# A change to a kernel

A Trainium2 kernel in Tile for eight cores. Each change is traced through the code before it is run; then its result is given, and at the end why.

## The inputs

From the reference program:

~~~python
D_MODEL = 1024
BATCH = 1
SEQ = 512
DEPTH = 2
GRID_W = 64
QBLOCK = 128
NORM_EPS = 1e-6
ROPE_THETA = 10000.0
NEG_INF = -1e30
MLA_HEADS = 8
MLA_Q_RANK = 384
MLA_KV_RANK = 256
MLA_NOPE = 64
MLA_ROPE = 32
MLA_V = 64
DIL_PAIRS = ((128, 1), (512, 4), (2048, 16))
DIL_HALF = 64
DIL_SLOTS = 4
DIL_GROUPS = len(DIL_PAIRS)
DIL_HEADS = DIL_SLOTS * DIL_GROUPS
DIL_HEAD_DIM = 64
GQA_HEADS = 16
GQA_KV_HEADS = 4
GQA_HEAD_DIM = 64
FFN_HIDDEN = -(-8 * D_MODEL // (3 * 256)) * 256
IN_A = MLA_Q_RANK + MLA_KV_RANK + MLA_ROPE
IN_B = 3 * DIL_HEADS * DIL_HEAD_DIM
MIX_IN = IN_A + IN_B
MIX_OUT = MLA_HEADS * MLA_V + DIL_SLOTS * DIL_HEAD_DIM
N_EVEN = (DEPTH + 1) // 2
N_ODD = DEPTH // 2
kernel_name = "hybrid_mla_dilated_axial_gqa_encoder"
_drawn_inputs = setup_float32
def setup_float32(seed: int = 0) -> dict:
    key = jax.random.key(0)
    ks = jax.random.split(key, 18)
    f32 = jnp.float32
    def w(k, shape, fan_in):
        return jax.random.normal(k, shape, f32) * fan_in ** -0.5
    def gain(k, shape):
        return 1.0 + 0.02 * jax.random.normal(k, shape, f32)
    ne, no = N_EVEN, N_ODD
    return {
        "x": jax.random.normal(ks[0], (BATCH, SEQ, D_MODEL), f32),
        "mix_norm_ab": gain(ks[1], (ne, D_MODEL)),
        "w_in_ab": w(ks[2], (ne, D_MODEL, MIX_IN), D_MODEL),
        "mla_q_norm": gain(ks[3], (ne, MLA_Q_RANK)),
        "mla_kv_norm": gain(ks[4], (ne, MLA_KV_RANK)),
        "mla_w_uq": w(ks[5], (ne, MLA_Q_RANK, MLA_HEADS, MLA_NOPE + MLA_ROPE), MLA_Q_RANK),
        "mla_w_ukv": w(ks[6], (ne, MLA_KV_RANK, MLA_HEADS, MLA_NOPE + MLA_V), MLA_KV_RANK),
        "w_out_ab": w(ks[7], (ne, MIX_OUT, D_MODEL), MIX_OUT),
        "mix_norm_c": gain(ks[8], (no, D_MODEL)),
        "gqa_w_q": w(ks[9], (no, D_MODEL, GQA_HEADS * GQA_HEAD_DIM), D_MODEL),
        "gqa_w_kv": w(ks[10], (no, D_MODEL, 2 * GQA_KV_HEADS * GQA_HEAD_DIM), D_MODEL),
        "gqa_q_norm": gain(ks[11], (no, GQA_HEAD_DIM)),
        "gqa_k_norm": gain(ks[12], (no, GQA_HEAD_DIM)),
        "gqa_w_o": w(ks[13], (no, GQA_HEADS * GQA_HEAD_DIM, D_MODEL), GQA_HEADS * GQA_HEAD_DIM),
        "ffn_norm": gain(ks[14], (DEPTH, D_MODEL)),
        "ffn_w_in": w(ks[15], (DEPTH, D_MODEL, 2 * FFN_HIDDEN), D_MODEL),
        "ffn_w_out": w(ks[16], (DEPTH, FFN_HIDDEN, D_MODEL), FFN_HIDDEN),
        "final_norm": gain(ks[17], (D_MODEL,)),
    }
def setup_float32(seed=0):
    import zlib
    import numpy as np
    out = dict(_drawn_inputs(seed))
    spreads = {}
    factors = {'mix_norm_ab': 8.0,
     'mla_q_norm': 8.0,
     'mla_kv_norm': 8.0,
     'mix_norm_c': 8.0,
     'gqa_q_norm': 8.0,
     'gqa_k_norm': 8.0,
     'ffn_norm': 2.682,
     'final_norm': 2.87}
    for name, (base, spread) in spreads.items():
        noise = np.random.default_rng([zlib.crc32(name.encode()), seed]).standard_normal(out[name].shape)
        drawn = base * np.exp(spread * noise) if base else spread * noise
        out[name] = __import__('jax').numpy.asarray(drawn.astype(out[name].dtype))
    for name, factor in factors.items():
        out[name] = (out[name] * factor).astype(out[name].dtype)
    return out
def setup_inputs():
    return {k: jnp.asarray(v).astype(jnp.bfloat16) for k, v in setup_float32(0).items()}
~~~

## The kernel

This version passes the check below. Parts that the changes do not touch are left out, as marked.

~~~python
import numpy as np
import ml_dtypes
from concourse import bass, mybir
A = mybir.ActivationFunctionType
OP = mybir.AluOpType
AX = mybir.AxisListType
BF = mybir.dt.bfloat16
F16 = mybir.dt.float16
F32 = mybir.dt.float32
FR = mybir.dt.float32r
GROUP = [list(range(8))]
EPS = 1e-6
HID = 352
FFN = 2816
def input_shard_spec():
    return {}
def _mask_bias():
    t = np.zeros((8, 128, 2, 1024), np.float32)
    slopes = np.exp2(-8.0 * np.arange(1, 13) / 12)
    a = np.arange(256)
    for c in range(8):
        slot, par = c // 2, c % 2
        own, oth = 2 * a + par, 2 * a + 1 - par
        blocks = []
        for g, dil, keys in ((0, 1, own), (0, 1, oth), (1, 4, own), (2, 16, own)):
            d = np.abs(own[:, None] - keys[None, :])
            ok = (d % dil == 0) & (d // dil <= 64)
            blocks.append(np.where(ok, -slopes[g * 4 + slot] * d, -1e30))
        t[c] = np.concatenate(blocks, 1).reshape(2, 128, 1024).transpose(1, 0, 2)
    return t
def _angles(pos, dim):
    f = 10000.0 ** (-np.arange(0, dim, 2, dtype=np.float32) / np.float32(dim))
    ang = pos.astype(np.float32)[:, None] * f[None, :].astype(np.float32)
    return np.cos(ang).T, np.sin(ang).T
def _rope_local():
    c, s = _angles(np.arange(512), 32)
    t = np.zeros((8, 128, 64), np.float32)
    for core in range(8):
        sl = slice(core * 64, core * 64 + 64)
        t[core, 64:80], t[core, 80:96] = c[:, sl], c[:, sl]
        t[core, 96:112], t[core, 112:128] = -s[:, sl], s[:, sl]
    return t
def _rope_axial():
    tok = np.arange(512)
    cr, sr = _angles(tok // 64, 32)
    cc, sc = _angles(tok % 64, 32)
    cos = np.concatenate([cr, cr, cc, cc], 0)
    sin = np.concatenate([-sr, sr, -sc, sc], 0)
    sin = sin.reshape(2, 2, 16, 512)[:, ::-1].reshape(64, 512)
    return np.stack([np.concatenate([cos, cos], 0), np.concatenate([sin, sin], 0)], 1).astype(np.float32)
def _swap_matrix():
    m = np.zeros((128, 128), np.float32)
    for i in range(128):
        m[i ^ 16, i] = 1.0
    return m
def kernel(tc, ins, outs):
    nc = tc.nc
    V, S, G, T = nc.vector, nc.scalar, nc.gpsimd, nc.tensor
    bdt = ml_dtypes.bfloat16
    c_ident = nc.inline_tensor(np.eye(128, dtype=np.float32).astype(bdt), name="c_ident")
    c_swap = nc.inline_tensor(_swap_matrix().astype(bdt), name="c_swap")
    c_bias = nc.inline_tensor(_mask_bias(), name="c_bias")
    c_rope = nc.inline_tensor(_rope_local(), name="c_rope")
    c_axial = nc.inline_tensor(_rope_axial(), name="c_axial")
    x_d = ins["x"][0]
    def dma(out, in_, eng=None):
        return (eng or nc.sync).dma_start(out=out, in_=in_)
    from contextlib import ExitStack
    ET = mybir.EngineType
    DEP = mybir.DependencyInfo(mybir.DependencyClass.Sync, mybir.DependencyReason.DATA)
    def gate(d, on):
        if on is not None:
            tc.add_manual_dep(d.ins, on.ins.name, DEP, reason="dma pacing")
        return d
    with tc.sbuf_pool(name="cst", bufs=1) as cp, tc.sbuf_pool(name="wts", bufs=1) as wp, tc.sbuf_pool(
        name="act", bufs=1
    ) as ap, tc.sbuf_pool(name="wrk", bufs=2) as kp, tc.psum_pool(name="ps", bufs=1) as pp, ExitStack() as later:
        later.enter_context(tc.manual_schedule(engines={ET.PE, ET.Activation, ET.DVE, ET.SP}))
        l0_stack = ExitStack()
        zp = l0_stack.enter_context(tc.sbuf_pool(name="l0", bufs=1))
        def ps(name="ps", n=512, dt=F32, tag="ps", bufs=8):
            return pp.tile([128, n], dt, name=name, tag=tag, bufs=bufs)
        w_ab = ins["w_in_ab"][0]
        w_a = zp.tile([128, 8, 768], BF, name="w_a")
        def load_wa(i, n):
            dma(w_a[:, i : i + n, 0:672], w_ab[i * 128 : (i + n) * 128, 0:672].rearrange("(k p) n -> p k n", p=128))
        load_wa(0, 2)
        pid = nc.sync.partition_id()
        half = pid // 2
        par = pid % 2
        gn = cp.tile([16, 128], BF, name="gn")
        gn2 = cp.tile([48, 128], BF, name="gn2")
        identb = cp.tile([128, 128], BF, name="identb")
        dma(identb[:], c_ident[:, :], S)
        for r, n, src in (
            (0, 8, ins["mix_norm_ab"][0]),
            (8, 3, ins["mla_q_norm"][0]),
            (11, 2, ins["mla_kv_norm"][0]),
        ):
            dma(gn[r : r + n, :], src.rearrange("(k p) -> k p", p=128), S)
        S.preload_act_table_set("natural_log_exp_and_others")
        xl = zp.tile([64, 1024], BF, name="xl")
        dma(xl[:], x_d[bass.ds(pid * 64, 64), :])
        xt = []
        x4t = zp.tile([128, 4, 1024], BF, name="x4t", tag="xb")
        xv = x_d.rearrange("(a two) d -> two a d", two=2)
        for t in range(4):
            x_t = x4t[:, t, :]
            pr = par if t < 2 else 1 - par
            r0 = (t % 2) * 128
            dma(x_t, xv[bass.ds(pr, 1), r0 : r0 + 128, :].rearrange("o a d -> (o a) d"))
            xt.append(x_t)
        for i in (2, 4, 6):
            load_wa(i, 2)
        w_d = zp.tile([128, 8, 9, 64], BF, name="w_d")
        def load_wd(i):
            which, g = ((0, 0), (0, 1), (0, 2), (1, 1), (1, 2), (1, 0), (2, 0), (2, 1), (2, 2))[i]
            src = w_ab[:, bass.ds(672 + which * 768 + g * 256 + half * 64, 64)]
            dma(w_d[:, :, i, :], src.rearrange("(k p) n -> p k n", p=128))
        rope = cp.tile([128, 64], F32, name="rope")
        w_ukv = zp.tile([128, 2, 8, 128], BF, name="w_ukv")
        w_uq = zp.tile([128, 3, 8, 128], BF, name="w_uq")
        for i in range(4):
            load_wd(i)
        dma(rope[:], c_rope[bass.ds(pid, 1), :, :].rearrange("o p f -> (o p) f"))
        dma(w_ukv[:], ins["mla_w_ukv"][0].rearrange("(k p) h n -> p k h n", p=128))
        for i in range(4, 6):
            load_wd(i)
        for k in range(3):
            dma(w_uq[:, k, :, 0:96], ins["mla_w_uq"][0][k * 128 : k * 128 + 128])
        for i in range(6, 9):
            load_wd(i)
        for r, n, src in (
            (0, 8, ins["mix_norm_c"][0]),
            (8, 8, ins["ffn_norm"][0]),
            (16, 8, ins["ffn_norm"][1]),
            (24, 8, ins["final_norm"][:]),
        ):
            dma(gn2[r : r + n, :], src.rearrange("(k p) -> k p", p=128))
        for r, nm in ((32, "gqa_q_norm"), (33, "gqa_k_norm")):
            for e in range(2):
                dma(gn2[r : r + 1, e * 64 : e * 64 + 64], ins[nm][0].rearrange("(o p) -> o p", o=1))
        w_o = wp.tile([128, 8, 1024], BF, name="w_o", tag="w_o")
        axial = wp.tile([128, 2, 512], F32, name="axial")
        w_q = wp.tile([128, 8, 128], BF, name="w_q")
        w_k = wp.tile([128, 8, 64], BF, name="w_k")
        w_v = wp.tile([128, 8, 64], BF, name="w_v")
        swapm = cp.tile([128, 128], BF, name="swapm")
        def load_late(on):
            gate(dma(swapm[:], c_swap[:, :]), on)
            load_ffn_in(w_fi, 0, (0,))
            dma(axial[:], c_axial[:, :, :])
            dma(w_k[:], ins["gqa_w_kv"][0][:, bass.ds(half * 64, 64)].rearrange("(k p) n -> p k n", p=128))
            dma(w_q[:], ins["gqa_w_q"][0][:, bass.ds(pid * 128, 128)].rearrange("(k p) n -> p k n", p=128))
            dma(w_v[:], ins["gqa_w_kv"][0][:, bass.ds(256 + half * 64, 64)].rearrange("(k p) n -> p k n", p=128))
        def load_ffn_in(w, l, gus=range(2), on=None):
            for gu in gus:
                src = ins["ffn_w_in"][l][:, bass.ds(gu * FFN + pid * HID, HID)]
                gate(dma(w[:, :, gu, :], src.rearrange("(k p) n -> p k n", p=128)), on)
        def load_ffn_out(w, l, rr, on=None):
            r0, r1 = rr[0] * HID, rr[-1] * HID + HID
            src = ins["ffn_w_out"][l][r0:r1, 0:512].rearrange("(r h) n -> h r n", h=HID)
            for j in range(2):
                gate(dma(w[:, rr[0] : rr[-1] + 1, j, :], src[j * 128 : j * 128 + 128]), on if j == 0 else None)
            dma(w[0:96, rr[0] : rr[-1] + 1, 2, :], src[256:352])
        def load_ffn_part(w, l):
            dma(w[:, 0:2, :], ins["ffn_w_out"][l][bass.ds(pid * HID, 256), 512:1024].rearrange("(j p) n -> p j n", p=128))
            dma(w[0:96, 2, :], ins["ffn_w_out"][l][bass.ds(pid * HID + 256, 96), 512:1024])
        w_fi = wp.tile([128, 8, 2, HID], BF, name="w_fi", tag="w_fi")
        identf = cp.tile([128, 128], F32, name="identf")
        ident16 = cp.tile([128, 128], F16, name="ident16")
        onesb = cp.tile([128, 128], BF, name="onesb")
        V.memset(onesb[:], 1.0)
        onesf = cp.tile([128, 128], F32, name="onesf")
        V.memset(onesf[:], 1.0)
        onr = cp.tile([128, 128], FR, name="onr")
        V.tensor_copy(onr[:], onesf[:])
        onmean = cp.tile([128, 128], BF, name="onmean")
        V.memset(onmean[:], 1.0 / 1024)
        blk = cp.tile([128, 128], BF, name="blk")
        V.memset(blk[:], 0.0)
        V.memset(blk[0:64, 0:64], 1.0 / 64)
        V.memset(blk[64:128, 64:128], 1.0 / 64)
        r64 = cp.tile([128, 128], BF, name="r64")
        V.memset(r64[:], 1.0 / 64)
        on64 = cp.tile([64, 128], BF, name="on64")
        V.memset(on64[:], 1.0 / 64)
        eps1 = cp.tile([128, 1], F32, name="eps1")
        V.memset(eps1[:], EPS)
        zrow = cp.tile([1, 512], BF, name="zrow")
# ... lines 191 to 193 left out
        Vd = zp.tile([128, 8, 65], F16, name="Vd")
        V.memset(Vd[:, :, 64:65], 1.0)
        Vm = ap.tile([128, 4, 65], F16, name="Vm")
        G.memset(Vm[:, :, 64:65], 1.0)
        Vg = ap.tile([128, 4, 65], F16, name="Vg")
        G.memset(Vg[:, :, 64:65], 1.0)
        payq = zp.tile([128, 8, 2, 64], F16, name="payq")
        payk = zp.tile([128, 8, 3, 64], F16, name="payk")
        G.memset(payk[96:128, :, 0:2, :], 0.0)
        def keep_busy(n, rhs):
            o = ps("busy")
            for _ in range(n):
                T.matmul(o[:], lhsT=onesb[:], rhs=rhs, start=True, stop=True)
        keep_busy(9, onesb[:, 0:1].broadcast_to([128, 512]))
        gp = ps("gp", 512, BF)
        T.transpose(gp[:, 0:13], gn[0:13, :], identb[0:13, 0:13])
        gains = cp.tile([128, 16], F32, name="gains")
# ... lines 211 to 216 left out
        def rstd(out, in_, scale=1.0, eps=True):
            if eps:
                S.activation(out=out, in_=in_, func=A.Ln, scale=scale, bias=eps1[0 : out.shape[0], :])
            else:
                S.activation(out=out, in_=in_, func=A.Ln, scale=scale)
            return S.activation(out=out, in_=out, func=A.Exp, scale=-0.5)
        def bc(a, n):
            return a.unsqueeze(2).broadcast_to([a.shape[0], a.shape[1], n])
        def bc1(a, n):
            return a.unsqueeze(1).broadcast_to([a.shape[0], n, a.shape[1]])
        def zero_bank(o):
            T.matmul(o, lhsT=zrow[:, 0:128], rhs=zrow[:], start=True, stop=False)
        def scales(t, g0):
            sl = kp.tile([128, 2, 64], F32, name="sl")
            s2 = ap.tile([128, 64], F32, name="s2", tag="s2", bufs=2)
            gs = ap.tile([128, 8, 64], F32, name="gs", tag="gs", bufs=2)
            S.activation(out=sl[:, 0, :], in_=t, func=A.Ln, bias=onesf[:, 0:1])
            S.activation(out=sl[:, 1, :], in_=sl[:, 0, :], func=A.Exp, scale=-0.5)
            S.activation(out=s2[:], in_=sl[:, 0, :], func=A.Exp, scale=-1.0)
            def table():
                V.tensor_tensor(out=gs[:], in0=bc(gains2[:, g0 : g0 + 8], 64), in1=bc1(sl[:, 1, :], 8), op=OP.mult)
            return gs, s2, table
        msl = ap.tile([64, 1], F32, name="msl")
        junk = zp.tile([128, 1024], BF, name="junk", tag="Pd", bufs=2)
# ... lines 241 to 244 left out
        xg = zp.tile([128, 8, 64], F32, name="xg0")
        V.tensor_tensor(out=xg[:], in0=xlp[:].rearrange("p (k t) -> p k t", k=8), in1=bc(gains[:, 0:8], 64), op=OP.mult)
        xlh = zp.tile([128, 8, 64], BF, name="xlh")
        xll = zp.tile([128, 8, 64], BF, name="xll")
        S.copy(xlh[:], xg[:])
        V.tensor_tensor(out=xll[:], in0=xg[:], in1=xlh[:], op=OP.subtract)
        al = ap.tile([64, 1], F32, name="al")
        V.tensor_scalar(out=al[:], in0=msl[:], scalar1=1.0 / 1024, scalar2=EPS, op0=OP.mult, op1=OP.add)
        alhl = ap.tile([64, 2], BF, name="alhl")
        V.tensor_copy(alhl[:, 0:1], al[:])
        V.tensor_tensor(out=alhl[:, 1:2], in0=al[:], in1=alhl[:, 0:1], op=OP.subtract)
        ms = ap.tile([128, 4], F32, name="ms")
        def mean_sq(t):
            S.activation(out=junk[:], in_=xt[t], func=A.Square, accum_out=ms[:, t : t + 1])
        xh = zp.tile([128, 8, 512], BF, name="xh")
        xlo = zp.tile([128, 8, 512], BF, name="xlo")
        def x_transpose(k):
            xp = ps("xp", 512, BF)
            for t in range(4):
                T.transpose(xp[:, t * 128 : t * 128 + 128], xt[t][:, k * 128 : k * 128 + 128], identb[:])
            S.activation(out=xh[:, k, :], in_=xp[:], func=A.Copy, scale=gains[:, k : k + 1])
            V.scalar_tensor_tensor(out=xlo[:, k, :], in0=xp[:], scalar=gains[:, k : k + 1], in1=xh[:, k, :], op0=OP.mult, op1=OP.subtract)
# ... lines 267 to 276 left out
        zsq = zp.tile([128, 5, 64], FR, name="zsq")
        S.activation(out=zsq[:], in_=zv[:, 0:5, :], func=A.Square)
        mean_sq(0)
        zg = zp.tile([128, 5, 64], F32, name="zg")
        V.tensor_tensor(out=zg[:], in0=zv[:, 0:5, :], in1=bc(gains[:, 8:13], 64), op=OP.mult)
        junkv = zp.tile([128, 1024], BF, name="junkv", tag="Pd", bufs=2)
        def mean_sq_v(t):
            V.scalar_tensor_tensor(out=junkv[:], in0=xt[t], scalar=1.0, in1=xt[t], op0=OP.mult, op1=OP.mult, accum_out=ms[:, t : t + 1])
        QA = [zp.tile([128, 256], F16, name=f"QA{g}") for g in range(3)]
        KA = [zp.tile([128, 512 if g == 0 else 256], F16, name=f"KA{g}") for g in range(3)]
        KL = [zp.tile([128, 512 if g == 0 else 256], F16, name=f"KL{g}") for g in range(3)]
        for g in range(3):
            G.memset(KL[g][64:128, :], 0.0)
        def dproj_half(p, c, n, c0, j):
            lw = w_d[:, :, c : c + n, :].rearrange("p k c n -> p k (c n)")
            for k in range(8):
                T.matmul(p[0 : n * 64, 0:256], lhsT=lw[:, k, :], rhs=(xh, xlo)[j][:, k, c0 : c0 + 256], start=(k == 0 and j == 0), stop=(k == 7 and j == 1))
        def dproj_mm(c, n, c0):
            p = ps("dp")
            for j in range(2):
                dproj_half(p, c, n, c0, j)
            return p
        def dproj_out(p, tiles, c0):
            n = len(tiles)
            f = zp.tile([128, 256], F32, name="f", bufs=2)
            V.tensor_tensor(out=f[0 : n * 64, :], in0=p[0 : n * 64, 0:256], in1=rs[0 : n * 64, c0 : c0 + 256], op=OP.mult)
            cs = slice(c0, c0 + 256)
            for i, (w, g) in enumerate(tiles):
                sl = slice(i * 64, i * 64 + 64)
                if w == 0:
                    S.mul(QA[g][0:64, :], f[sl, :], 0.125)
                    V.scalar_tensor_tensor(out=QA[g][64:128, :], in0=f[sl, :], scalar=0.125, in1=QA[g][0:64, :], op0=OP.mult, op1=OP.subtract)
                else:
                    ot = slice(64 - i * 64, 128 - i * 64)
                    S.copy(KA[g][sl, cs], f[sl, :])
                    gate((V if g == 2 else G).tensor_tensor(out=KL[g][0:64, cs], in0=f[sl, :], in1=KA[g][sl, cs], op=OP.subtract), gq if g < 2 else None)
                    if g == 0:
                        S.copy(KA[g][ot, cs], f[sl, :])
                    else:
                        gate(G.tensor_copy(KA[g][ot, cs], KA[g][sl, cs]), gq)
        p1 = ps("dp")
        dproj_half(p1, 0, 2, 0, 0)
        st = ps("st")
        for l in range(2):
            T.matmul(st[:, 0:64], lhsT=alhl[:, l : l + 1].broadcast_to([64, 128]), rhs=identb[0:64, 0:64], start=l == 0, stop=l == 1)
        for i, (m0, m1) in enumerate(((0, 3), (3, 5))):
            o = st[:, 64 + i * 64 : 128 + i * 64]
# ... lines 324 to 327 left out
        rz = ap.tile([128, 3, 64], F32, name="rz")
        se = ap.tile([128, 3, 64], F32, name="se")
# ... lines 330 to 332 left out
        kr = zp.tile([128, 3, 64], F32, name="kr")
        V.tensor_tensor(out=kr[64:128, 0, :], in0=zv[64:128, 5, :], in1=rope[64:128, :], op=OP.mult)
        V.tensor_tensor(out=kr[64:96, 1, :], in0=kr[64:96, 0, :], in1=kr[96:128, 0, :], op=OP.add)
# ... lines 336 to 339 left out
        V.tensor_tensor(out=zg[:, 0:3, :], in0=zg[:, 0:3, :], in1=bc1(rz[:, 1, :], 3), op=OP.mult)
        V.tensor_tensor(out=zg[:, 3:5, :], in0=zg[:, 3:5, :], in1=bc1(rz[:, 2, :], 2), op=OP.mult)
        ch = zp.tile([128, 5, 64], F16, name="ch")
        cl = zp.tile([128, 5, 64], F16, name="cl")
        V.tensor_copy(ch[:], zg[:])
        V.tensor_tensor(out=cl[:], in0=zg[:], in1=ch[:], op=OP.subtract)
        V.tensor_tensor(out=kr[64:96, 2, :], in0=kr[64:96, 1, :], in1=rz[64:96, 0, :], op=OP.mult)
        chd = zp.tile([128, 2, 2, 64], F16, name="chd")
        S.copy(chd[:], ch[:, 3:5, :].unsqueeze(2).broadcast_to([128, 2, 2, 64]))
        krb = bc1(kr[64:96, 2, :], 8)
        S.copy(payk[64:96, :, 0, :], krb)
        mean_sq_v(2)
        V.tensor_tensor(out=payk[64:96, :, 1, :], in0=krb, in1=payk[64:96, :, 0, :], op=OP.subtract)
        SC = float(np.float32(96.0) ** np.float32(-0.5))
        ropes = zp.tile([128, 64], F32, name="ropes")
# ... lines 355 to 359 left out
        kv_ = kps[:].rearrange("p (h t) -> p h t", t=64)
        for h in range(8):
            for k in range(2):
                for j, cc in enumerate((ch, cl)):
                    T.matmul(kv_[0:64, h, :], lhsT=w_ukv[:, k, h, 0:64], rhs=cc[:, 3 + k, :], start=(k == 0 and j == 0), stop=(k == 1 and j == 1))
        vps = ps("vps")
        for k in range(2):
            T.matmul(vps[:], lhsT=chd[:, k].rearrange("p e t -> p (e t)"), rhs=w_ukv[:, k, :, 64:128], start=k == 0, stop=k == 1)
        S.copy(payk[0:64, :, 0, :], kv_[0:64])
        V.tensor_tensor(out=payk[0:64, :, 1, :], in0=kv_[0:64], in1=payk[0:64, :, 0, :], op=OP.subtract)
        S.copy(payk[:, :, 2, :], vps[:].rearrange("p (h d) -> p h d", d=64))
        mean_sq_v(3)
        xres = ap.tile([128, 8, 64], F32, name="xres", tag="xres", bufs=2)
        S.copy(xres[:], xlp[:].rearrange("p (k t) -> p k t", k=8))
        rcol = ap.tile([128, 4], F32, name="rcol")
        rstd(rcol[:], ms[:], scale=1.0 / 1024)
        rhl = ap.tile([128, 2, 4], BF, name="rhl")
        V.tensor_copy(rhl[:, 0, :], rcol[:])
        V.tensor_tensor(out=rhl[:, 1, :], in0=rcol[:], in1=rhl[:, 0, :], op=OP.subtract)
        R5q = zp.tile([128, 2, 8, 64], F16, name="R5q")
        R5k = zp.tile([128, 3, 8, 64], F16, name="R5k")
        R2 = ap.tile([128, 2, 8, 64], F16, name="R2")
        pay2 = ap.tile([128, 8, 64], F16, name="pay2")
        R2m = R2[0:64, 0]
        R2d = R2[64:128, 1, :, 0:32]
        c0_stack = ExitStack()
        cc0 = c0_stack.enter_context(tc.collective(replica_groups=GROUP, shared_outs=[R5q[0:96], R5k[:], R2m, R2d], sems=4))
        def send(cc, i, out, in_, **kw):
            inc = cc.remote_dma_broadcast_einops(out, in_, remote_sem=cc.sems[i], **kw)
            cc.wait_inc(cc.sems[i], inc, acquire=[out])
# ... lines 390 to 397 left out
        for t in range(4):
            for l in range(2):
                T.matmul(rsp[:, t * 128 : t * 128 + 128], lhsT=rhl[:, l, t : t + 1].broadcast_to([128, 128]), rhs=identb[:], start=l == 0, stop=l == 1)
        rs = zp.tile([128, 512], F32, name="rs")
        S.copy(rs[:], rsp[:])
        p3 = dproj_mm(4, 2, 0)
        p4 = dproj_mm(5, 1, 256)
        qr = zp.tile([128, 2, 8, 64], F32, name="qr", tag="sb", bufs=2)
        V.tensor_tensor(out=qr[64:128, 0], in0=qv[64:128], in1=bc1(ropes[64:128, :], 8), op=OP.mult)
        S.mul(payq[0:64, :, 0, :], qv[0:64], SC)
        V.tensor_tensor(out=qr[64:96, 1], in0=qr[64:96, 0], in1=qr[96:128, 0], op=OP.add)
        S.copy(payq[64:96, :, 0, :], qr[64:96, 1])
        V.scalar_tensor_tensor(out=payq[0:64, :, 1, :], in0=qv[0:64], scalar=SC, in1=payq[0:64, :, 0, :], op0=OP.mult, op1=OP.subtract)
        gq = V.tensor_tensor(out=payq[64:96, :, 1, :], in0=qr[64:96, 1], in1=payq[64:96, :, 0, :], op=OP.subtract)
        send(cc0, 0, R5q[0:96], payq[0:96], rearrange="R p S a t -> S p a R t")
        bias = zp.tile([128, 2, 1024], F32, name="bias", tag="xb")
        gate(dma(bias[:], c_bias[bass.ds(pid, 1)].rearrange("o p t n -> (o p) t n")), gq)
        dproj_out(p1, ((0, 0), (0, 1)), 0)
        dproj_out(p2, ((0, 2), (1, 1)), 0)
        dproj_out(p3, ((1, 2), (1, 0)), 0)
        dproj_out(p4, ((1, 0),), 256)
        for t in range(4):
            vp = ps("vp")
            n = 192 if t < 2 else 64
            for k in range(8):
                T.matmul(vp[:, 0:n], lhsT=xh[:, k, t * 128 : t * 128 + 128], rhs=w_d[:, k, 6:9, :].rearrange("p g n -> p (g n)")[:, 0:n], start=k == 0, stop=k == 7)
            S.activation(out=Vd[:, t, 0:64], in_=vp[:, 0:64], func=A.Copy, scale=rcol[:, t : t + 1])
            if t < 2:
                for g in (1, 2):
                    S.activation(out=Vd[:, 2 + 2 * g + t, 0:64], in_=vp[:, g * 64 : g * 64 + 64], func=A.Copy, scale=rcol[:, t : t + 1])
        def scores(terms, nmx, t):
            sp = ps("sp")
            for i, (l, r) in enumerate(terms):
                T.matmul(sp[:], lhsT=l, rhs=r, start=i == 0, stop=i == len(terms) - 1)
            V.tensor_reduce(out=nmx[:, t : t + 1], in_=sp[:], axis=AX.X, op=OP.max, negate=True)
            return sp
        def probs(sp, nmx, P, t):
            return S.activation(out=P[:, t, :], in_=sp[:], func=A.Exp, bias=nmx[:, t : t + 1])
        def transpose_pair(P, PT, i, copy):
            tp = ps("tp", 1024, F16)
            for tt in range(2):
                for kt in range(4):
                    c = (tt * 4 + kt) * 128
                    T.transpose(tp[:, c : c + 128], P[:, i * 2 + tt, kt * 128 : kt * 128 + 128], ident16[:])
            copy(PT[:, i], tp[:].rearrange("p (t k q) -> p t k q", t=2, k=4))
        def pv(lhs, v_of, nt, nk, on):
            op_ = ps("op")
            ov = op_[:, 0 : nt * 65].rearrange("p (t d) -> p t d", d=65)
            for t in range(nt):
                for i in range(nk):
                    T.matmul(ov[:, t, :], lhsT=lhs(t, i), rhs=v_of(i), start=i == 0, stop=i == nk - 1)
            rin = kp.tile([128, 4], F32, name="rin")
            def finish():
                V.reciprocal(out=rin[:, 0:nt], in_=ov[:, :, 64])
                V.tensor_tensor(out=on, in0=ov[:, :, 0:64], in1=bc(rin[:, 0:nt], 64), op=OP.mult)
            return finish
        def m5(b, t=None, n=96):
            v = (R5q[0:n, b] if b < 2 else R5k[0:n, b - 2]).rearrange("p r t -> p (r t)")
            return v if t is None else v[:, t * 128 : t * 128 + 128]
        mxd = ap.tile([128, 2, 2], F32, name="mxd")
        PTd = zp.tile([128, 8, 256], BF, name="PTd")
        def dil_scores(t):
            qs = slice(t * 128, t * 128 + 128)
            P = zp.tile([128, 1024], BF, name="Pd", bufs=2)
            sb = zp.tile([128, 1024], F32, name="sb", tag="sb", bufs=2)
            for b in range(2):
                sp = ps("spd")
                for i, kk in enumerate((KA, KL)):
                    if b == 0:
                        T.matmul(sp[:], lhsT=QA[0][:, qs], rhs=kk[0][:], start=i == 0, stop=i == 1)
                    else:
                        T.matmul(sp[:, 0:256], lhsT=QA[1][:, qs], rhs=kk[1][:], start=i == 0, stop=i == 1)
                if b == 1:
                    for i, kk in enumerate((KA, KL)):
                        T.matmul(sp[:, 256:512], lhsT=QA[2][:, qs], rhs=kk[2][:], start=i == 0, stop=i == 1)
                cs = slice(b * 512, b * 512 + 512)
                V.tensor_tensor_reduce(
                    out=sb[:, cs], in0=sp[:], in1=bias[:, t, cs], scale=-1.0, scalar=3.0e38 if b == 0 else mxd[:, t, 0:1],
                    op0=OP.add, op1=OP.min, accum_out=mxd[:, t, b : b + 1],
                )
            return P, sb
        def dil_exp(t, P, sb):
            S.activation(out=P[:], in_=sb[:], func=A.Exp, scale=-1.0, bias=mxd[:, t, 1:2])
        def dil_transpose(t, P, copy):
            tp = ps("tp", 1024, BF)
            for kt in range(8):
                T.transpose(tp[:, kt * 128 : kt * 128 + 128], P[:, kt * 128 : kt * 128 + 128], identb[:])
            copy(PTd[:, :, t * 128 : t * 128 + 128], tp[:].rearrange("p (k q) -> p k q", q=128))
        nmx = kp.tile([128, 4], F32, name="nmx")
        P = zp.tile([128, 4, 512], F16, name="P")
        PT = zp.tile([128, 2, 2, 4, 128], F16, name="PT")
        sps = [scores([(m5(0, t), m5(2)), (m5(0, t), m5(3)), (m5(1, t), m5(2))], nmx, t) for t in range(4)]
        for t in range(4):
            gp0 = probs(sps[t], nmx, P, t)
            if t == 0:
                load_late(gp0)
        pd = [dil_scores(0)]
        transpose_pair(P, PT, 0, S.copy)
        pd.append(dil_scores(1))
        dil_exp(0, *pd[0])
        gp2 = ps("gp2", 512, BF)
        T.transpose(gp2[:, 0:34], gn2[0:34, :], identb[0:34, 0:34])
        gains2 = cp.tile([128, 40], F32, name="gains2")
        V.tensor_copy(gains2[:, 0:34], gp2[:, 0:34])
        transpose_pair(P, PT, 1, V.tensor_copy)
        dil_exp(1, *pd[1])
        for t in range(2):
            dil_transpose(t, pd[t][0], V.tensor_copy)
        sc0 = scales(se[:, 0, :], 8)
        r5v = R5k[:, 2].rearrange("p (j e) t -> p j e t", e=2)
# ... lines 508 to 510 left out
        onm = kp.tile([128, 4, 64], F16, name="onm")
        fm = pv(lambda t, i: PT[:, t // 2, t % 2, i, :], lambda i: Vm[:, i, :], 4, 4, onm[:])
        fm()
        ond = kp.tile([128, 2, 64], F16, name="ond")
        fd = pv(lambda t, i: PTd[:, i, t * 128 : t * 128 + 128], lambda i: Vd[:, i, :], 2, 8, ond[:])
        fd()
        otm = ps("otm", 512, F16)
        for t in range(4):
            T.transpose(otm[0:64, t * 128 : t * 128 + 128], onm[:, t, :], ident16[:])
        V.tensor_copy(pay2[0:64], otm[0:64, :].rearrange("p (s i) -> p s i", i=64))
        send(cc0, 2, R2m, pay2[0:64], rearrange="R p S f -> S p R f")
        otd = ps("otd", 512, F16)
        for t in range(2):
            T.transpose(otd[0:64, t * 128 : t * 128 + 128], ond[:, t, :], ident16[:])
        payd = ap.tile([128, 8, 32], F16, name="payd")
        gm = V.tensor_copy(payd[64:128], otd[0:64, 0:256].rearrange("p (s i) -> p s i", i=32))
        send(cc0, 1, R2d, payd[64:128], rearrange="R p S f -> S p R f")
        sc0[2]()
        c0_stack.close()
        w_fo = wp.tile([128, 8, 3, 512], BF, name="w_fo", tag="w_fo")
        load_ffn_in(w_fi, 0, (1,), on=gq)
        dma(w_o[64:128, 0:4, :], ins["w_out_ab"][0][512:768, :].rearrange("(s p) n -> p s n", p=64))
        dma(w_o[0:64, :, :], ins["w_out_ab"][0][0:512, :].rearrange("(r p) n -> p r n", p=64))
        load_ffn_out(w_fo, 0, range(0, 2))
        load_ffn_out(w_fo, 0, range(2, 4), on=gm)
        def halves(hf):
            return slice(hf * 4, hf * 4 + 4)
        def stage_out(x_old, quarters, sc=None, cc=None, xa=None):
            x = ap.tile([128, 8, 64], F32, name="xres", tag="xres", bufs=2)
            sq = kp.tile([128, 8, 64], BF, name="sq")
            for q in range(4):
                ks = slice(q * 2, q * 2 + 2)
                ov = quarters(q)
                V.tensor_tensor(out=x[:, ks], in0=ov, in1=x_old[:, ks], op=OP.add)
                if cc:
                    xo = ap.tile([128, 2, 64], F16, name="xo", tag=f"xo{q}")
                    V.tensor_tensor(out=xo[:], in0=x[:, ks], in1=sc[0][:, ks], op=OP.mult)
                    send(cc, q, xa[q][:], xo[:], repeat="R p k t -> S p k R t")
                if q % 2:
                    S.activation(out=sq[:, halves(q // 2)], in_=x[:, halves(q // 2)], func=A.Square)
            return x, sq
        def quarter_bank(name):
            return ps(name)[:, 0:128].rearrange("p (m t) -> p m t", t=64)
        def attn_out(lhs, rhs, first=None):
            def quarter(q):
                o = quarter_bank("oproj")
                for m in (q * 2, q * 2 + 1):
                    for r in range(8):
                        i = T.matmul(o[:, m % 2, :], lhsT=lhs(r, m), rhs=rhs(r), start=r == 0, stop=r == 7)
                        if first and m == 0 and r == 0:
                            first(i)
                return o
            return quarter
        def mean_square(sq):
            mp = ps("mp")
            for k in range(8):
                T.matmul(mp[:, 0:64], lhsT=onmean[:], rhs=sq[:, k, :], start=k == 0, stop=k == 7)
            return mp
        def ratio2(mp, s2):
            q2 = kp.tile([128, 64], F32, name="q2")
            V.scalar_tensor_tensor(out=q2[:], in0=mp[:, 0:64], scalar=EPS, in1=s2[:], op0=OP.add, op1=OP.mult)
            return q2
        def columns(xa):
            return [xa[k // 2][:, k % 2].rearrange("p r t -> p (r t)") for k in range(8)]
        ovd = [ps(f"oprojd{i}")[:, 0:256].rearrange("p (m t) -> p m t", t=64) for i in range(2)]
        for m in range(8):
            for s in range(4):
                T.matmul(
                    ovd[m // 4][:, m % 4, :].rearrange("p (i e) -> p e i", e=2), lhsT=w_o[64:128, s, m * 128 : m * 128 + 128],
                    rhs=R2[64:128, 1, 2 * s : 2 * s + 2, 0:32], start=s == 0, stop=s == 3,
                )
        xd = ap.tile([128, 8, 64], F32, name="xres", tag="xres", bufs=2)
        for hf in range(2):
            V.tensor_tensor(out=xd[:, halves(hf)], in0=ovd[hf], in1=xres[:, halves(hf)], op=OP.add)
        l0_stack.close()
        l1p = later.enter_context(tc.sbuf_pool(name="l1", bufs=1, reuse_waits="tile"))
        def xhalves():
            return [l1p.tile([128, 2, 8, 64], F16, name="xall", tag=f"xall{q}", bufs=2) for q in range(4)]
        def open_ffn():
            xa = xhalves()
            hp = [l1p.tile([128, 8, 64], F16, name="hp", tag=f"hp{j}") for j in range(3)]
            rc = [l1p.tile([128, 8, 64], F16, name="rc", tag=f"rc{j}") for j in range(3)]
            ra = l1p.tile([128, 8, 64], F32, name="ra", tag="ra")
            stack = ExitStack()
            cc = stack.enter_context(
                tc.collective(replica_groups=GROUP, shared_outs=[t[:] for t in xa] + [rc[j][0 : NJ[j]] for j in range(3)] + [ra[:]], sems=8)
            )
            return stack, cc, xa, hp, rc, ra
        NJ = (128, 128, 96)
        def ffn(opened, sq, s2, g_next, w_fi, w_fo, w_fp, mid, extra=None):
            stack, cc, xa, hp, rc, ra = opened
            xk = columns(xa)
            sc = None
            rall = ra[:].rearrange("p r t -> p (r t)")
            for j in range(3):
# ... lines 606 to 610 left out
                for c, (p, gu, k) in enumerate(order):
                    i = T.matmul(p[0:n, :], lhsT=w_fi[:, k, gu, j * 128 : j * 128 + n], rhs=xk[k], start=k == 0, stop=k == 7)
                    if j == 0 and c == 3:
                        mp = mean_square(sq)
                        q2 = ratio2(mp, s2)
                        rl = kp.tile([128, 64], F32, name="rl")
                        i = rstd(rl[:], q2[:], eps=False)
                        send(cc, 7, ra[:], rl[:], repeat="R p t -> S p R t")
                        if g_next is not None:
                            sc = scales(mp[:, 0:64], g_next)
                        S.preload_act_table_set("silu_and_others")
                        mid(i)
                g1 = l1p.tile([128, 512], F32, name="g1", bufs=2)
                V.tensor_tensor(out=g1[0:n, :], in0=pg[0:n, :], in1=rall[0:n], op=OP.mult)
                sg = l1p.tile([128, 512], F32, name="sg", bufs=2)
# ... lines 626 to 635 left out
            def out(cc, base, rb):
                pb = [l1p.tile([128, 8, 2, 64], F16, name="pb", tag=f"pb{i}") for i in range(2)]
# ... lines 638 to 650 left out
                def terms(j, q):
                    n = NJ[j]
                    for m in (q * 2, q * 2 + 1):
                        for r in range(8):
                            T.matmul(oq[q][:, m % 2, :], lhsT=w_fo[0:n, r, j, m * 128 : m * 128 + 128], rhs=rc[j][0:n, r, :], start=False, stop=(j == 2 and m % 2 == 1 and r == 7))
                for o in oq:
                    T.matmul(o, lhsT=zrow[:, 0:128], rhs=zrow[:, 0:128], start=True, stop=False)
# ... lines 658 to 660 left out
                def quarter(q):
                    if q < 2:
                        terms(2, q)
                        return oq[q]
                    o = quarter_bank("osum")
                    for r in range(8):
                        T.matmul(o, lhsT=ident16[:], rhs=rb[q - 2][:, r, :], start=r == 0, stop=r == 7)
                    return o
                return quarter
            return sc, out
        opened = open_ffn()
        tq = l1p.tile([128, 2, 512], F32, name="tq")
        tk = l1p.tile([64, 2, 512], F32, name="tk")
        sw16 = cp.tile([128, 128], F16, name="sw16")
        ii = cp.tile([64, 2, 2, 64], F16, name="ii")
        kA = l1p.tile([128, 512], F16, name="kA")
        qA = l1p.tile([128, 512], F16, name="qA")
        def prep1():
            V.tensor_scalar(out=tk[:], in0=axial[0:64], scalar1=gains2[0:64, 33:34], scalar2=None, op0=OP.mult)
            V.tensor_scalar(out=tq[:], in0=axial[:], scalar1=gains2[:, 32:33], scalar2=0.125, op0=OP.mult, op1=OP.mult)
            G.tensor_copy(sw16[:], swapm[:])
            for e in range(2):
                G.tensor_copy(ii[:, 0, e, :], identb[0:64, 0:64])
                G.tensor_copy(ii[:, 1, e, :], swapm[0:64, 0:64])
        x1, sq1 = stage_out(
            xd, attn_out(lambda r, m: w_o[0:64, r, m * 128 : m * 128 + 128], lambda r: R2[0:64, 0, r, :]), sc0, opened[1], opened[2]
        )
        prep1()
        keep_busy(3, w_fi[:, 0].rearrange("p g n -> p (g n)")[:, 0:512])
        w_o1 = wp.tile([128, 8, 1024], BF, name="w_o1", tag="w_o")
        w_fp = l1p.tile([128, 3, 512], BF, name="w_fp", tag="w_fp", bufs=2)
        def load_o1(i, on=None):
            gate(dma(w_o1[:, i * 4 : i * 4 + 4], ins["gqa_w_o"][0][i * 512 : i * 512 + 512].rearrange("(r p) n -> p r n", p=128)), on)
        def mid0(i):
            load_ffn_out(w_fo, 0, range(4, 6), on=i)
            load_ffn_out(w_fo, 0, range(6, 8))
            load_ffn_part(w_fp, 0)
            load_o1(0)
        sc1, out0 = ffn(opened, sq1, sc0[1], 0, w_fi, w_fo, w_fp, mid0)
        R3 = ap.tile([128, 8, 64], F16, name="R3")
        pay3 = ap.tile([128, 8, 64], F16, name="pay3")
        xa = xhalves()
        qa = l1p.tile([128, 8, 64], BF, name="qa")
        rb = [l1p.tile([128, 8, 128], F16, name="rb", tag=f"rb{i}") for i in range(2)]
        c1_stack = ExitStack()
        cc1 = c1_stack.enter_context(tc.collective(replica_groups=GROUP, shared_outs=[t[:] for t in xa + rb] + [R3[:], qa[:]], sems=8))
        x2, sq2 = stage_out(x1, out0(cc1, 6, rb), sc1, cc1, xa)
        xk = columns(xa)
        keep_busy(2, w_o1[:, 0, 0:512])
        kp_, qp = ps("kp1"), ps("qp1")
        def k_mm(ks):
            for k in ks:
                i = T.matmul(kp_[0:64, :], lhsT=w_k[:, k, :], rhs=xk[k], start=k == 0, stop=k == 7)
            return i
        def q_mm(ks):
            for k in ks:
                T.matmul(qp[:], lhsT=w_q[:, k, :], rhs=xk[k], start=k == 0, stop=k == 7)
        k_mm((0, 1))
        q_mm((0, 1))
        mp2 = mean_square(sq2)
        q2_ = ratio2(mp2, sc1[1])
        qhl = kp.tile([128, 64], BF, name="qhl")
        V.tensor_scalar(out=qhl[0:64, :], in0=q2_[0:64, :], scalar1=EPS, scalar2=None, op0=OP.mult)
        g1 = V.scalar_tensor_tensor(out=qhl[64:128, :], in0=q2_[64:128, :], scalar=EPS, in1=qhl[0:64, :], op0=OP.mult, op1=OP.subtract)
        send(cc1, 5, qa[:], qhl[:], repeat="R p t -> S p R t")
        sc2 = scales(mp2[:, 0:64], 16)
        k_mm((2, 3))
        q_mm((2,))
        k_mm((4, 5))
        k_mm((6, 7))
        q_mm((3, 4, 5))
        eq = qa[:].rearrange("p r t -> p (r t)")
        w_fi1 = wp.tile([128, 8, 2, HID], BF, name="w_fi", tag="w_fi")
        load_ffn_in(w_fi1, 1, on=g1)
        load_o1(1)
        w_fo1 = wp.tile([128, 8, 3, 512], BF, name="w_fo", tag="w_fo")
        w_fp1 = l1p.tile([128, 3, 512], BF, name="w_fp", tag="w_fp", bufs=2)
        load_ffn_out(w_fo1, 1, range(0, 2))
        vp = ps("vp1")
        def values(ts):
            for t in ts:
                for k in range(8):
                    T.matmul(vp[:, t * 64 : t * 64 + 64], lhsT=xk[k][:, t * 128 : t * 128 + 128], rhs=w_v[:, k, :], start=k == 0, stop=k == 7)
        def square(p, n):
            sq = l1p.tile([128, 512], BF, name="sq1", bufs=2)
            S.activation(out=sq[0:n, :], in_=p[0:n, :], func=A.Square)
            return sq
        def stat_mm(sq, n, on):
            mp = ps("mp1")
            T.matmul(mp[:], lhsT=on, rhs=sq[0:n, :], start=True, stop=False)
            T.matmul(mp[:], lhsT=r64[:], rhs=eq, start=False, stop=True)
            return mp
        def stat(mp, half):
            r = l1p.tile([128, 512], F32, name="r1", bufs=2)
            S.activation(out=r[:], in_=mp[:], func=A.Ln)
            half()
            S.activation(out=r[:], in_=r[:], func=A.Exp, scale=-0.5)
            return r
        def tables(p, n, tab):
            ab = l1p.tile([128, 2, 512], F16, name="ab", bufs=2)
            V.tensor_tensor(out=ab[0:n], in0=bc1(p[0:n, :], 2), in1=tab[:], op=OP.mult)
            return ab
        def rotate(ab, n, ia, ib):
            rp = ps("rp")
            T.matmul(rp[:], lhsT=ia, rhs=ab[0:n, 0, :], start=True, stop=False)
            T.matmul(rp[:], lhsT=ib, rhs=ab[0:n, 1, :], start=False, stop=True)
            return rp
        sqk = square(kp_, 64)
        abk = tables(kp_, 64, tk)
        mpk = stat_mm(sqk, 64, on64[:])
        q_mm((6, 7))
        sqq = []
        rk = stat(mpk, lambda: sqq.append(square(qp, 128)))
        krp = rotate(abk, 64, ii[:, 0].rearrange("p e n -> p (e n)"), ii[:, 1].rearrange("p e n -> p (e n)"))
        abq = tables(qp, 128, tq)
        rq = stat(stat_mm(sqq[0], 128, blk[:]), lambda: None)
        values((0, 1, 2))
        vq = ps("vq")
        for t in range(4):
            T.matmul(vq[:, t : t + 1], lhsT=eq[:, t * 128 : t * 128 + 128], rhs=r64[:, 0:1], start=True, stop=True)
        rcv = kp.tile([128, 4], F32, name="rcv")
        S.activation(out=rcv[:], in_=vq[:, 0:4], func=A.Ln, scale=1.0 / EPS)
        S.activation(out=rcv[:], in_=rcv[:], func=A.Exp, scale=-0.5)
        V.tensor_tensor(out=kA[0:64, :], in0=krp[0:64, :], in1=rk[0:64, :], op=OP.mult)
        qrp = rotate(abq, 128, ident16[:], sw16[:])
        values((3,))
        V.tensor_tensor(out=qA[:], in0=qrp[:], in1=rq[:], op=OP.mult)
# ... lines 788 to 790 left out
        on2 = kp.tile([128, 4, 2, 64], F16, name="on2")
        nmx1 = [kp.tile([128, 4], F32, name="nmx") for _ in range(2)]
        P1 = [l1p.tile([128, 4, 512], F16, name="P", tag=f"P{h}") for h in range(2)]
        PT1 = [l1p.tile([128, 2, 2, 4, 128], F16, name="PT", tag=f"PT{h}") for h in range(2)]
        sp1 = [[None] * 4 for _ in range(2)]
        def sc(h, t):
            sl = slice(h * 64, h * 64 + 64)
            sp1[h][t] = scores([(qA[sl, t * 128 : t * 128 + 128], kA[sl, :])], nmx1[h], t)
        def pr(h, t):
            probs(sp1[h][t], nmx1[h], P1[h], t)
        def pv1(h):
            return pv(lambda t, i: PT1[h][:, t // 2, t % 2, i, :], lambda i: Vg[:, i, :], 4, 4, on2[:, :, h, :])
# ... lines 803 to 823 left out
        for t in range(4):
            T.transpose(ot3[:, t * 128 : t * 128 + 128], on2[:, t].rearrange("p e d -> p (e d)"), ident16[:])
        keep_busy(4, w_o1[:, 0, 0:512])
        V.tensor_copy(pay3[:], ot3[:].rearrange("p (s i) -> p s i", i=64))
        send(cc1, 4, R3[:], pay3[:], rearrange="R p S f -> S p R f")
        c1_stack.close()
        opened = open_ffn()
        x3, sq3 = stage_out(
            x2, attn_out(lambda r, m: w_o1[:, r, m * 128 : m * 128 + 128], lambda r: R3[:, r, :]), sc2, opened[1], opened[2]
        )
        keep_busy(2, w_o1[:, 0, 0:512])
        def mid1(i):
            load_ffn_out(w_fo1, 1, range(2, 4), on=i)
            load_ffn_part(w_fp1, 1)
            load_ffn_out(w_fo1, 1, range(4, 6))
            load_ffn_out(w_fo1, 1, range(6, 8))
        _, out1 = ffn(opened, sq3, sc2[1], None, w_fi1, w_fo1, w_fp1, mid1)
        yall = [l1p.tile([64, 8, 256], BF, name=f"yall{q}") for q in range(4)]
        rb = [l1p.tile([128, 8, 128], F16, name="rb", tag=f"rb{i}") for i in range(2)]
        f_stack = ExitStack()
        cc = f_stack.enter_context(tc.collective(replica_groups=GROUP, shared_outs=[t[:] for t in yall + rb], sems=6))
        x4, sq = stage_out(x3, out1(cc, 4, rb))
        yt = l1p.tile([64, 4, 256], BF, name="yt")
        xg_ = kp.tile([128, 8, 64], F32, name="xg_")
        mp = ps("mp")
        for hf in range(2):
            V.tensor_tensor(out=xg_[:, halves(hf)], in0=x4[:, halves(hf)], in1=bc(gains2[:, 24 + hf * 4 : 28 + hf * 4], 64), op=OP.mult)
        for k in range(8):
            T.matmul(mp[0:64, 0:1], lhsT=sq[:, k, :], rhs=onmean[:, 0:1], start=k == 0, stop=k == 7)
        rf = kp.tile([64, 1], F32, name="rf")
        rstd(rf[:], mp[0:64, 0:1])
        ov_ = outs[0][0].rearrange("(r p) (q f) -> q p r f", p=64, q=4)
        for q in range(4):
# ... lines 857 to 861 left out
            else:
                V.tensor_scalar(out=yt[:, q, :], in0=yp[0:64, 0:256], scalar1=rf[:], scalar2=None, op0=OP.mult)
            send(cc, q, yall[q][:], yt[:, q, :], repeat="R p f -> S p R f")
        f_stack.close()
# ... lines 866 to 868 left out
~~~

## The check

Each version is built for the chip and then run in the instruction-level simulator with its race detector on. The run must end, and the outputs must be finite and agree with the reference within bounds. A version can fail by a data race, a semaphore race, a deadlock, NaN or inf, wrong values, a read of memory that it has not written, or a refusal by the build. The simulator fills memory that was never written with NaN and refuses most reads of bytes that still belong to an earlier tile. Tile gives a tile its slot at its first write; tiles of one tag take their slots in the order in which the code first writes them, while other ready work may be reordered; a deadlock over slots is found when the kernel is built.

## Change 1, to the kernel above

~~~diff
--- before.py
+++ after.py
@@ -75,7 +75,7 @@
     with tc.sbuf_pool(name="cst", bufs=1) as cp, tc.sbuf_pool(name="wts", bufs=1) as wp, tc.sbuf_pool(
         name="act", bufs=1
     ) as ap, tc.sbuf_pool(name="wrk", bufs=2) as kp, tc.psum_pool(name="ps", bufs=1) as pp, ExitStack() as later:
-        later.enter_context(tc.manual_schedule(engines={ET.PE, ET.Activation, ET.DVE, ET.SP}))
+        later.enter_context(tc.manual_schedule(engines={ET.PE, ET.Activation, ET.DVE, ET.SP, ET.Pool}))
         l0_stack = ExitStack()
         zp = l0_stack.enter_context(tc.sbuf_pool(name="l0", bufs=1))
         def ps(name="ps", n=512, dt=F32, tag="ps", bufs=8):
@@ -141,15 +141,12 @@
             for e in range(2):
                 dma(gn2[r : r + 1, e * 64 : e * 64 + 64], ins[nm][0].rearrange("(o p) -> o p", o=1))
         w_o = wp.tile([128, 8, 1024], BF, name="w_o", tag="w_o")
-        axial = wp.tile([128, 2, 512], F32, name="axial")
+        axial = wp.tile([64, 2, 512], F32, name="axial")
         w_q = wp.tile([128, 8, 128], BF, name="w_q")
         w_k = wp.tile([128, 8, 64], BF, name="w_k")
         w_v = wp.tile([128, 8, 64], BF, name="w_v")
         swapm = cp.tile([128, 128], BF, name="swapm")
-        def load_late(on):
-            gate(dma(swapm[:], c_swap[:, :]), on)
-            load_ffn_in(w_fi, 0, (0,))
-            dma(axial[:], c_axial[:, :, :])
+        def load_kvq():
             dma(w_k[:], ins["gqa_w_kv"][0][:, bass.ds(half * 64, 64)].rearrange("(k p) n -> p k n", p=128))
             dma(w_q[:], ins["gqa_w_q"][0][:, bass.ds(pid * 128, 128)].rearrange("(k p) n -> p k n", p=128))
             dma(w_v[:], ins["gqa_w_kv"][0][:, bass.ds(256 + half * 64, 64)].rearrange("(k p) n -> p k n", p=128))
@@ -167,6 +164,7 @@
             dma(w[:, 0:2, :], ins["ffn_w_out"][l][bass.ds(pid * HID, 256), 512:1024].rearrange("(j p) n -> p j n", p=128))
             dma(w[0:96, 2, :], ins["ffn_w_out"][l][bass.ds(pid * HID + 256, 96), 512:1024])
         w_fi = wp.tile([128, 8, 2, HID], BF, name="w_fi", tag="w_fi")
+        bias = zp.tile([128, 2, 1024], F32, name="bias", tag="xb")
         identf = cp.tile([128, 128], F32, name="identf")
         ident16 = cp.tile([128, 128], F16, name="ident16")
         onesb = cp.tile([128, 128], BF, name="onesb")
@@ -371,6 +369,9 @@
         mean_sq_v(3)
         xres = ap.tile([128, 8, 64], F32, name="xres", tag="xres", bufs=2)
         S.copy(xres[:], xlp[:].rearrange("p (k t) -> p k t", k=8))
+        dma(bias[:], c_bias[bass.ds(pid, 1)].rearrange("o p t n -> (o p) t n"))
+        dma(swapm[:], c_swap[:, :])
+        load_ffn_in(w_fi, 0, (0,))
         rcol = ap.tile([128, 4], F32, name="rcol")
         rstd(rcol[:], ms[:], scale=1.0 / 1024)
         rhl = ap.tile([128, 2, 4], BF, name="rhl")
@@ -410,8 +411,12 @@
         V.scalar_tensor_tensor(out=payq[0:64, :, 1, :], in0=qv[0:64], scalar=SC, in1=payq[0:64, :, 0, :], op0=OP.mult, op1=OP.subtract)
         gq = V.tensor_tensor(out=payq[64:96, :, 1, :], in0=qr[64:96, 1], in1=payq[64:96, :, 0, :], op=OP.subtract)
         send(cc0, 0, R5q[0:96], payq[0:96], rearrange="R p S a t -> S p a R t")
-        bias = zp.tile([128, 2, 1024], F32, name="bias", tag="xb")
-        gate(dma(bias[:], c_bias[bass.ds(pid, 1)].rearrange("o p t n -> (o p) t n")), gq)
+        w_fo = wp.tile([128, 8, 3, 512], BF, name="w_fo", tag="w_fo")
+        load_ffn_in(w_fi, 0, (1,), on=gq)
+        dma(w_o[64:128, 0:4, :], ins["w_out_ab"][0][512:768, :].rearrange("(s p) n -> p s n", p=64))
+        dma(w_o[0:64, :, :], ins["w_out_ab"][0][0:512, :].rearrange("(r p) n -> p r n", p=64))
+        load_ffn_out(w_fo, 0, range(0, 2))
+        dma(axial[:], c_axial[0:64, :, :])
         dproj_out(p1, ((0, 0), (0, 1)), 0)
         dproj_out(p2, ((0, 2), (1, 1)), 0)
         dproj_out(p3, ((1, 2), (1, 0)), 0)
@@ -489,8 +494,6 @@
         sps = [scores([(m5(0, t), m5(2)), (m5(0, t), m5(3)), (m5(1, t), m5(2))], nmx, t) for t in range(4)]
         for t in range(4):
             gp0 = probs(sps[t], nmx, P, t)
-            if t == 0:
-                load_late(gp0)
         pd = [dil_scores(0)]
         transpose_pair(P, PT, 0, S.copy)
         pd.append(dil_scores(1))
@@ -527,11 +530,6 @@
         send(cc0, 1, R2d, payd[64:128], rearrange="R p S f -> S p R f")
         sc0[2]()
         c0_stack.close()
-        w_fo = wp.tile([128, 8, 3, 512], BF, name="w_fo", tag="w_fo")
-        load_ffn_in(w_fi, 0, (1,), on=gq)
-        dma(w_o[64:128, 0:4, :], ins["w_out_ab"][0][512:768, :].rearrange("(s p) n -> p s n", p=64))
-        dma(w_o[0:64, :, :], ins["w_out_ab"][0][0:512, :].rearrange("(r p) n -> p r n", p=64))
-        load_ffn_out(w_fo, 0, range(0, 2))
         load_ffn_out(w_fo, 0, range(2, 4), on=gm)
         def halves(hf):
             return slice(hf * 4, hf * 4 + 4)
@@ -676,8 +674,9 @@
         kA = l1p.tile([128, 512], F16, name="kA")
         qA = l1p.tile([128, 512], F16, name="qA")
         def prep1():
-            V.tensor_scalar(out=tk[:], in0=axial[0:64], scalar1=gains2[0:64, 33:34], scalar2=None, op0=OP.mult)
-            V.tensor_scalar(out=tq[:], in0=axial[:], scalar1=gains2[:, 32:33], scalar2=0.125, op0=OP.mult, op1=OP.mult)
+            V.tensor_scalar(out=tk[:], in0=axial[:], scalar1=gains2[0:64, 33:34], scalar2=None, op0=OP.mult)
+            for e in range(2):
+                V.tensor_scalar(out=tq[e * 64 : e * 64 + 64], in0=axial[:], scalar1=gains2[0:64, 32:33], scalar2=0.125, op0=OP.mult, op1=OP.mult)
             G.tensor_copy(sw16[:], swapm[:])
             for e in range(2):
                 G.tensor_copy(ii[:, 0, e, :], identb[0:64, 0:64])
@@ -695,7 +694,7 @@
             load_ffn_out(w_fo, 0, range(4, 6), on=i)
             load_ffn_out(w_fo, 0, range(6, 8))
             load_ffn_part(w_fp, 0)
-            load_o1(0)
+            load_kvq()
         sc1, out0 = ffn(opened, sq1, sc0[1], 0, w_fi, w_fo, w_fp, mid0)
         R3 = ap.tile([128, 8, 64], F16, name="R3")
         pay3 = ap.tile([128, 8, 64], F16, name="pay3")
@@ -706,7 +705,7 @@
         cc1 = c1_stack.enter_context(tc.collective(replica_groups=GROUP, shared_outs=[t[:] for t in xa + rb] + [R3[:], qa[:]], sems=8))
         x2, sq2 = stage_out(x1, out0(cc1, 6, rb), sc1, cc1, xa)
         xk = columns(xa)
-        keep_busy(2, w_o1[:, 0, 0:512])
+        keep_busy(2, onesb[:, 0:1].broadcast_to([128, 512]))
         kp_, qp = ps("kp1"), ps("qp1")
         def k_mm(ks):
             for k in ks:
@@ -732,6 +731,7 @@
         eq = qa[:].rearrange("p r t -> p (r t)")
         w_fi1 = wp.tile([128, 8, 2, HID], BF, name="w_fi", tag="w_fi")
         load_ffn_in(w_fi1, 1, on=g1)
+        load_o1(0)
         load_o1(1)
         w_fo1 = wp.tile([128, 8, 3, 512], BF, name="w_fo", tag="w_fo")
         w_fp1 = l1p.tile([128, 3, 512], BF, name="w_fp", tag="w_fp", bufs=2)
~~~

### Trace

1. The hunks, in order.
 - Hunk 1: `manual_schedule` gains `ET.Pool`, so Pool instructions take code order.
 - Hunk 2: `axial` becomes [64, 2, 512] F32 in `wp`; `load_late` becomes `load_kvq`, which keeps only w_k, w_q and w_v.
 - Hunk 3: the `bias` tile() call (tag "xb", pool `zp`) moves up, after `w_fi`.
 - Hunk 4: after `S.copy(xres...)`, SP loads bias (without its gate), swapm and w_fi half 0.
 - Hunk 5: after `send(cc0, 0, ...)`, SP loads w_fi half 1 (gated on gq), both w_o parts, w_fo rows 0-1 and `c_axial[0:64]`; the `w_fo` tile() call moves here.
 - Hunk 6: the `load_late(gp0)` call goes.
 - Hunk 7: the old loads after `c0_stack.close()` go; w_fo rows 2-3 stay there.
 - Hunk 8: `prep1` reads the 64-row axial and writes tq in two halves.
 - Hunk 9: `mid0` calls `load_kvq()` in place of `load_o1(0)`.
 - Hunk 10: `keep_busy(2, ...)` streams onesb in place of w_o1.
 - Hunk 11: `load_o1(0)` comes after `load_ffn_in(w_fi1, 1, on=g1)`.

2. Hunk 1, Pool order. Can a Pool instruction now stand in front of one that it needs? The printed Pool work is the memsets of Vm, Vg, payk and KL, the KL and KA work in `dproj_out` gated on gq, and the copies in `prep1`. The gate target gq is a Vector instruction written before `dproj_out(p1, ...)`, and it needs qv and ropes, neither of which comes from the later Pool instructions. `G.tensor_copy(sw16[:], swapm[:])` needs the swapm DMA, now queued much earlier. Every printed Pool instruction reads values written earlier in the text, so code order agrees with data order here.

3. Hunk 1, collectives. The engine that issues a send and its wait is not printed; take Pool as the harsher case. `send` issues the broadcast and then calls `wait_inc`, so each core sends item i before it waits for item i. All eight cores run the same text, so no core waits for a send that a peer holds behind that same wait. In `stage_out` the trips q = 0, 1, 2, 3 send xo0 to xo3, and xo1 needs only `x[:, 2:4]`, made from earlier data.

4. Could an entry to a collective wait for a buffer that is read only later? For cc1, xa takes the second slot of each xall tag (bufs=2); its rb, R3 and qa are new. The bytes that l1 takes over from `zp` were last used before `l0_stack.close()`. The second `open_ffn` takes back xall slot 0, read by ffn 0, and the rc and ra tiles, read by ffn 0 and `out0`; all of that lies earlier in the text. The last rb reuses tags rb0 and rb1, read by the osum matmuls while x2 was made, earlier too. The body of `out` (lines 638-650) is not printed, so its sends cannot be traced; nothing printed gives a cycle.

5. Hunks 3 and 4, bias against x4t. Both use tag "xb" with bufs=1, so bias takes its slot at its first write, which waits for the last reader of x4t. Is any x4t read written after that DMA? The readers are `x_transpose`, `mean_sq` and `mean_sq_v`. `mean_sq_v(3)` is just above. `mean_sq(1)` is not visible, but `rstd(rcol[:], ms[:])` directly after the new loads reads all four columns of ms, so column 1 must be written before. `dproj_half(p1, 0, 2, 0, 0)` reads xh for k = 0..7, so all eight transposes are earlier. All readers precede the bias write, and the early tile() call by itself takes no slot.

6. SP order in hunk 4. SP stops at the bias DMA until `mean_sq_v(3)` ends. Does that work need a DMA queued behind it? Its data input is x4t alone, loaded near the start, and the work written before it on the ordered engines needs only loads queued earlier. The chain to gq needs w_uq, rope and w_ukv, all queued earlier. SP then stops at `load_ffn_in(w_fi, 0, (1,), on=gq)`, whose target needs nothing from behind it. No cycle on SP. The lost gate on bias was pacing; its reader `in1=bias[:, t, cs]` in `dil_scores` follows by the tile dependency.

7. Names in hunks 4 and 5: `load_ffn_in`, `load_ffn_out`, `w_fi`, `swapm`, `w_o` and `gm` or `gq` as used are each bound before the line that uses them. w_fi gets gu 0 at the first call and gu 1 at the second, so [:, :, 0:2, :] is full before ffn 0 and before `keep_busy(3, w_fi[:, 0]...)`. w_fo receives rows 0-1 here, rows 2-3 after `c0_stack.close()`, and 4-7 in `mid0`: eight rows. w_o receives partitions 64-127 for s = 0..3 and 0-63 for all r, as before.

8. Space. w_fo is 8·3·512·2 = 24576 bytes per partition. Before the change it was already first written ahead of `l0_stack.close()`, thus live beside `zp`. axial keeps 4096 bytes per partition whatever its row count. No growth.

9. Hunk 8. `c_axial` stacks `[cos, cos]` and `[sin, sin]` over 128 rows, so rows 0-63 equal rows 64-127. For e = 0 tq[0:64] and for e = 1 tq[64:128] take axial[0:64] times gains2[0:64, 32]. Is column 32 the same in both halves? gn2 row 32 is loaded with e = 0 and e = 1 from the same 64 gains, and the transpose puts them in gains2[0:64, 32] and [64:128, 32]; equal. Shapes are [64, 2, 512] on both sides. The tensor input and the pointer scalar both start at partition 0, and the Trainium skill's hang rule for Vector needs two SBUF tensor inputs in different quadrants; here there is one tensor input. An output at partition 64 from an input at 0 is also what `QA[g][64:128, :]` from f[0:64] does. The axial DMA precedes the read through the tile.

10. Hunk 9. w_k, w_q and w_v are first written in `mid0`, which runs inside `ffn(...)` for layer 0. Their first readers are `k_mm((0, 1))`, `q_mm((0, 1))` and `values`, after `stage_out` for x2. Written in time, under the same names. SP in `mid0` waits for `on=i`, the rstd instruction, which needs no later load.

11. Hunks 10 and 11. w_o1 shares tag "w_o" with w_o. Its first write is now `load_o1(0)` after w_fi1. Is w_o1 read before that? The only printed read in that span was `keep_busy(2, w_o1[:, 0, 0:512])`, and it now streams `onesb[:, 0:1].broadcast_to([128, 512])`, the operand form of the first `keep_busy`. The later reads, `keep_busy(4, ...)` and `attn_out`, follow both loads, rows 0-3 and 4-7. w_o's last readers are the `attn_out` matmuls for x1, earlier on PE. w_fi1 waits for w_fi's readers in ffn 0, also earlier, and g1 needs mean_square of sq2, not w_o1.

12. Weighing. No printed line gives an unwritten read, a cycle, a wrong value or an illegal operand. The riskiest new access is the bias DMA into the xb slot, closed by `rstd(rcol[:], ms[:])` and `mean_sq_v(3)` fixing all x4t readers before it. The remaining doubt is Pool's fixed order around collective entries and the unprinted sends in `out`, where a deadlock would be the form of failure. The forecast is a pass.

Verdict before the run: it passes the check (chance of passing: 82 in 100).

### Result

The version passed the check.

## Why change 1 passed

A near version read memory that it had not written, or went out of bounds:

~~~text
concourse.bass_interp.WorkerFailure: Worker process crashed during simulation: 1 (exit code 1), 2 (exit code 1), 3 (exit code 1), 4 (exit code 1), 5 (exit code 1), 6 (exit code 1), 8 (exit code 1)
Worker 1 raised RuntimeError: Attempt to read data for sbuf tensor w_o1_1068 (id: 126) accessed memory that's potentially conflicting with
- w_o_162 (line 143, id: 16)
(The other workers' errors are in this exception's `raised`, and on stderr.)
~~~

From that version to this one:

~~~diff
--- before.py
+++ after.py
@@ -706,5 +706,5 @@
         x2, sq2 = stage_out(x1, out0(cc1, 6, rb), sc1, cc1, xa)
         xk = columns(xa)
-        keep_busy(2, w_o1[:, 0, 0:512])
+        keep_busy(2, onesb[:, 0:1].broadcast_to([128, 512]))
         kp_, qp = ps("kp1"), ps("qp1")
         def k_mm(ks):
~~~

The place that could most easily have broken is the slot of tag "w_o". `w_o` and `w_o1` share it with one buffer, and a tile takes its slot only at its first write. The change moves `load_o1(0)` out of `mid0` to a place after `load_ffn_in(w_fi1, 1, on=g1)`. Between those two places stood a read, `keep_busy(2, w_o1[:, 0, 0:512])`. The near version kept that line. Its matmuls then read `w_o1` before any write, while the bytes still belonged to `w_o`, and the message names exactly this pair: a read of `w_o1_1068` conflicting with `w_o_162`.

The only differing line in this version is `keep_busy(2, onesb[:, 0:1].broadcast_to([128, 512]))`. `onesb` is written by `V.memset(onesb[:], 1.0)` at the start, so nothing printed reads `w_o1` before `load_o1(0)` and `load_o1(1)`. The later printed readers, `keep_busy(4, w_o1[:, 0, 0:512])`, `attn_out` for x3 and the `keep_busy(2, w_o1[:, 0, 0:512])` after x3, come after both loads, which fill rows 0-3 and 4-7.

The deciding rule comes from the check's terms and the message: a slot is taken at the first write, and most reads of bytes that still belong to an earlier tile are refused, this one among them.

On a chip. No chip run of this version is shown, and a pass in the simulator leaves that open.

The trace in hindsight. The forecast was right. Step 11 decided it: it found the moved first write of `w_o1`, the one read in between and the new operand that removes it. Step 11 left one later reader of `w_o1` out of its list, the `keep_busy(2, w_o1[:, 0, 0:512])` after x3; it too follows both loads, so the conclusion stands. Step 12 ranked the bias DMA as the riskiest new access; neither run tests that ranking, since the near version fails at the read that step 11 found and this version no longer has that read. Step 3 took "Pool as the harsher case" as a guess; `wait_inc` by default executes nothing and itself holds no engine. Step 3 also says that xo1 needs only `x[:, 2:4]`; it needs `sc[0][:, ks]` as well, which for x1 is written earlier by `sc0[2]()`. Step 4 rested on left-out lines for the body of `out`, and step 5 inferred `mean_sq(1)` from `rstd(rcol[:], ms[:])`. The pass settles the doubt about a build deadlock from Pool's fixed order, and, in the simulator only, the doubt about the bias slot.

To carry over. When a load into a tile that shares a one-buffer tag is moved later, list every read of the new tile between the old and the new place, warm-up matmuls such as `keep_busy` included.
